# A change to a kernel

A Trainium2 kernel in raw Bass. Each change is traced through the code before it is run; then its result is given, and at the end why.

## The inputs

From the reference program:

~~~python
D_MODEL = 1024
BATCH = 1
SEQ = 512
DEPTH = 1
ATTN_HEAD_DIM = 64
ATTN_WIDTH = D_MODEL // 2
ATTN_HEADS = ATTN_WIDTH // ATTN_HEAD_DIM
GLA_HEADS = 4
GLA_VAL_WIDTH = D_MODEL // 2
GLA_KEY_WIDTH = GLA_VAL_WIDTH // 2
GLA_DK = GLA_KEY_WIDTH // GLA_HEADS
GLA_DV = GLA_VAL_WIDTH // GLA_HEADS
GLA_GATE_RANK = 16
GLA_TAU = 16.0
GLA_CHUNK = 64
MIX_WIDTH = ATTN_WIDTH + GLA_VAL_WIDTH
IN_SPLITS = (ATTN_WIDTH, ATTN_WIDTH, ATTN_WIDTH,
             GLA_KEY_WIDTH, GLA_KEY_WIDTH, GLA_VAL_WIDTH, GLA_VAL_WIDTH, 2 * GLA_GATE_RANK)
IN_WIDTH = sum(IN_SPLITS)
DILATED_BRANCHES = ((128, 1), (512, 4), (2048, 16))
HALF_SPAN = 64
T5_BUCKETS = 32
T5_MAX_DISTANCE = 1024
NEG_INF = -1e30
N_EXPERTS = 32
TOP_K = 4
D_FF = D_MODEL
SWIGLU_LIMIT = 7.0
SWIGLU_ALPHA = 1.702
MOE_BLOCK = 128
NORM_EPS = 1e-5
kernel_name = "hybrid_dilated_attn_gla_moe_encoder"
_drawn_inputs = setup_inputs
def setup_inputs(seed: int = 0) -> dict:
    key = jax.random.key(seed)
    ks = jax.random.split(key, 20)
    f32 = jnp.float32
    nrm = lambda k, shape, s: jax.random.normal(k, shape, f32) * s
    return {
        "x": nrm(ks[0], (BATCH, SEQ, D_MODEL), 1.0),
        "norm1_g": 1.0 + nrm(ks[1], (DEPTH, D_MODEL), 0.02),
        "w_in": nrm(ks[2], (DEPTH, D_MODEL, IN_WIDTH), D_MODEL ** -0.5),
        "rel_bias": nrm(ks[3], (T5_BUCKETS, ATTN_HEADS), 0.5),
        "gla_wg_fwd": nrm(ks[4], (DEPTH, GLA_GATE_RANK, GLA_KEY_WIDTH), GLA_GATE_RANK ** -0.5),
        "gla_bg_fwd": nrm(ks[5], (DEPTH, GLA_KEY_WIDTH), 0.1),
        "gla_wg_bwd": nrm(ks[6], (DEPTH, GLA_GATE_RANK, GLA_KEY_WIDTH), GLA_GATE_RANK ** -0.5),
        "gla_bg_bwd": nrm(ks[7], (DEPTH, GLA_KEY_WIDTH), 0.1),
        "gla_norm_g": 1.0 + nrm(ks[8], (DEPTH, GLA_VAL_WIDTH), 0.02),
        "w_out": nrm(ks[9], (DEPTH, MIX_WIDTH, D_MODEL), MIX_WIDTH ** -0.5),
        "norm2_g": 1.0 + nrm(ks[10], (DEPTH, D_MODEL), 0.02),
        "router_w": nrm(ks[11], (DEPTH, D_MODEL, N_EXPERTS), D_MODEL ** -0.5),
        "router_b": nrm(ks[12], (DEPTH, N_EXPERTS), 0.01),
        "moe_w1": nrm(ks[13], (DEPTH, N_EXPERTS, D_MODEL, 2 * D_FF), D_MODEL ** -0.5),
        "moe_b1": nrm(ks[14], (DEPTH, N_EXPERTS, 2 * D_FF), 0.01),
        "moe_w2": nrm(ks[15], (DEPTH, N_EXPERTS, D_FF, D_MODEL), D_FF ** -0.5),
        "moe_b2": nrm(ks[16], (DEPTH, N_EXPERTS, D_MODEL), 0.01),
        "final_g": 1.0 + nrm(ks[17], (D_MODEL,), 0.02),
    }
def setup_inputs(seed=0):
    import zlib
    import numpy as np
    out = dict(_drawn_inputs(seed))
    spreads = {}
    factors = {'moe_b1': 8.0, 'moe_b2': 8.0, 'final_g': 2.874}
    for name, (base, spread) in spreads.items():
        noise = np.random.default_rng([zlib.crc32(name.encode()), seed]).standard_normal(out[name].shape)
        drawn = base * np.exp(spread * noise) if base else spread * noise
        out[name] = __import__('jax').numpy.asarray(drawn.astype(out[name].dtype))
    for name, factor in factors.items():
        out[name] = (out[name] * factor).astype(out[name].dtype)
    return out
~~~

## The kernel

This version passes the check below. Parts that the changes do not touch are left out, as marked.

~~~python
from contextlib import ExitStack
import numpy as np
import concourse.bass as bass
from concourse import mybir
F32 = mybir.dt.float32
I32 = mybir.dt.int32
U32 = mybir.dt.uint32
ALU = mybir.AluOpType
ACT = mybir.ActivationFunctionType
AX = mybir.AxisListType
P = 128
D, SEQ = 1024, 512
NT, NK = SEQ // P, D // P
HA, DH = 8, 64
NP = HA // 2
HG, DK, DV = 4, 64, 128
# ... lines 17 to 22 left out
E, TOPK, FF = 32, 4, 1024
NF = FF // P
LIMIT, ALPHA = 7.0, 1.702
SLOTS = 96
GR = 32
NG = SLOTS // GR
NJ = P // GR
THR = (SEQ - 1) // SLOTS
# ... lines 31 to 37 stand in the diff
TW = SEQ + 3 * P
CI, CU, CO, CIO = 0, 128, 256, 384
CTH = CIO + SLOTS
CTK = CTH + THR
CJ = CTK + NT
NCF = CJ + 1
V1, V2, VB, VG, NV = 0, 8, 16, 20, 24
# ... lines 45 to 74 left out
def pre_jobs():
    jobs = [(("vec",), "v")]
# ... lines 77 to 98 left out
    jobs = [(name, e, j % 8) for j, (name, e) in enumerate(jobs)]
    ring = 0
    late = []
    for t in range(NT):
# ... lines 103 to 105 left out
        if t:
            late += [(("rank", t - 1), "v")]
        if t == NT - 1:
            late += [(("xT", t, 0), "a")]
        late += [(("wo", t, 1), "v")]
    late += [(("xT", NT - 1, 1), "v"), (("lg", NT - 1), "v"), (("rank", NT - 1), "v"), (("total",), "v")]
# ... lines 112 to 119 stand in the diff
    ctx = ExitStack()
    def sem(name):
        return ctx.enter_context(nc.semaphore(name))
    SIZE = 53208
    RING = 40960
    mem = ctx.enter_context(nc.sbuf_tensor("mem", [P, SIZE], F32))
    def view(at, *shape, parts=P, dt=F32):
        n = int(np.prod(shape))
        assert at + n <= SIZE
        a = mem[0:parts, at:at + n]
        if dt is not F32:
            a = a.bitcast(dt)
        if len(shape) == 2:
            a = a.rearrange("p (a b) -> p a b", a=shape[0])
        if len(shape) == 3:
            a = a.rearrange("p (a b c) -> p a b c", a=shape[0], b=shape[1])
        if len(shape) == 4:
            a = a.rearrange("p (a b c d) -> p a b c d", a=shape[0], b=shape[1], c=shape[2])
        return a
# ... lines 139 to 157 left out
    ST = view(o_ga, 4, NCH, DV)
# ... lines 159 to 163 left out
    at = o_qd
    def take(n):
        nonlocal at
        at += n
        return at - n
    RWs = view(take(NK * E), NK, E)
    G2 = view(take(D), D)
# ... lines 171 to 181 stand in the diff
    o_l = RING
# ... lines 183 to 188 stand in the diff
    JUNK = view(o_t, D)
    HN = [view(o_t + D * q, D) for q in range(2)]
# ... lines 191 to 226 stand in the diff
    st4 = view(take(NT), NT)
    st16 = view(take(16), NT, HG)
    mx4, den4, rden = (view(take(16), 4, NT) for _ in range(3))
    MX = view(take(NT * 8), NT, 8)
    IX = view(take(NT * 8), NT, 8, dt=U32)
    IXF = view(take(NT * TOPK), NT, TOPK)
# ... lines 233 to 249 stand in the diff
    ident = CF[:, CI:CI + P]
    ones = CF[:, CO:CO + P]
    above = CF[:, CU:CU + P]
    thr = CF[:, CTH:CTH + THR].unsqueeze(1)
    bank = [ctx.enter_context(nc.psum_tensor(f"bank{i}", [P, 512], F32)) for i in range(8)]
# ... lines 255 to 261 stand in the diff
    count, last = {"v": 0, "a": 0}, {}
    for j, (_, e, b) in enumerate(jobs):
        count[e] += 1
# ... lines 265 to 267 left out
    bank_full = sem("bank_full")
    bank_empty = {"v": sem("bank_empty_v"), "a": sem("bank_empty_a")}
    def bank_of(name):
        return bank[jobs[index[name]][2]]
    def wait_empty(eng, *names):
        most = {}
        for n in names:
            j = index[n]
            most[jobs[j][1]] = max(most.get(jobs[j][1], 0), emptied[j])
        for e, v in most.items():
            eng.wait_ge(bank_empty[e], v)
    def wait_full(eng, name):
        eng.wait_ge(bank_full, index[name] + 1)
    s_ident, s_const, s_vec, s_oh, s_rel, s_wg = (sem(n) for n in (
        "ident_loaded", "const_loaded", "vec_loaded", "onehot_loaded", "relbias_loaded", "gatew_loaded"))
    s_x = [sem(f"x{t}_loaded") for t in range(NT)]
    s_win = {k: sem(f"win_{k}_loaded") for k in ("gqk", "gz", "gv", "go", "aq", "ak", "av")}
    s_relst, s_wo, s_rw = sem("rel_stored"), sem("wout_loaded"), sem("router_loaded")
    s_tb = [sem(f"toeplitz{i}_loaded") for i in range(4)]
    s_ms = sem("pool_memset")
    ch_v, ch_a = sem("vector_chain"), sem("scalar_chain")
    s_var, s_sq, s_sd = sem("variance_ready"), sem("squares_summed"), sem("root_taken")
    s_xn = sem("x_normalized")
    s_ln, s_b, s_gd, s_ex, s_k = (sem(n) for n in (
        "gate_log_ready", "decay_sum_ready", "decay_rest_ready", "decay_exp_ready", "decayed_ready"))
    s_sig0 = sem("out_gate_sigmoid")
    s_zero = sem("score_buffer_zero")
    s_os = sem("gla_out_ready")
    s_neg, s_p, s_rd, s_pn = (sem(n) for n in (
# ... lines 297 to 307 stand in the diff
    s_used = sem("weight_slot_used")
    s_idx, s_gath, s_yst = sem("indices_copied"), sem("tokens_gathered"), sem("y_added")
    s_xt = sem("xt_ready")
    s_b1, s_b1p = sem("b1_loaded"), sem("b1_spread")
# ... lines 312 to 318 stand in the diff
    LATE = 3
    STEPS = 9
# ... lines 321 to 323 left out
    def _(sp):
        for t in range(NT):
            sp.dma_start(X[:, t, :], x[t * P:(t + 1) * P, :]).then_inc(s_x[t], 16)
# ... lines 327 to 333 left out
        sp.dma_start(CF[:, P:NCF], const_f[:, P:NCF]).then_inc(s_const, 16)
# ... lines 335 to 342 left out
        sp.dma_start(RWs, router_w.rearrange("(k p) e -> p k e", p=P)).then_inc(s_rw, 16)
        sp.dma_start(G2, bass.AP(norm2_g.tensor, 0, [[0, P], [1, D]])).then_inc(s_rw, 16)
        sp.dma_start(SEL.rearrange("p a b -> p (a b)"), const_late).then_inc(s_rw, 16)
        sp.dma_start(RB, bass.AP(router_b.tensor, 0, [[0, P], [1, E]])).then_inc(s_rw, 16)
# ... lines 347 to 353 left out
        static_w1(1, 0)
        wait_full(sp, ("gT", HG - 1))
# ... lines 356 to 375 stand in the diff
                         ).then_inc(s_w1[q][k], 16)
        def load_w2(f, e):
            sp.dma_start(W2[:, 4 * f:4 * f + 4, :],
                         w2[bass.ds(e, 1), :, :].rearrange("e (p f) n -> (e p) f n", f=NF)[:, 4 * f:4 * f + 4, :]
                         ).then_inc(s_w2[f], 16)
        with sp.Fori(0, pairs) as i:
            for q in range(2):
# ... lines 383 to 388 stand in the diff
                    load_w1(q, k, e2)
                for f in range(2):
                    sp.wait_ge(s_used, 2 * USES * i + (USES * q + NK // 2 + f + 1))
                    load_w2(f, e1)
# ... lines 393 to 406 stand in the diff
            sp.wait_ge(s_fin, t + 1)
            sp.dma_start(out[t * P:(t + 1) * P, :], XF[:, t, :]).then_inc(s_out, 16)
        sp.wait_ge(s_out, 16 * NT)
    @block.tensor
    def _(pe):
        done = [0]
        def begin(name):
            j = index[name]
            if before[j] is not None:
                wait_empty(pe, jobs[before[j]][0])
            return bank_of(name)
        def full(name, ins):
            assert index[name] == done[0], (name, jobs[done[0]])
            done[0] += 1
            ins.then_inc(bank_full, 1)
# ... lines 422 to 546 left out
        def gla_out(t):
            wait_empty(pe, ("at", t, 0), ("at", t, 1), *[("ds", i, par) for i in range(4) for par in range(2)])
            for par in range(2):
                b = begin(("o", t, par))
                r = slice(DK * par, DK * par + DK)
                for fc in range(2):
# ... lines 553 to 558 left out
                    parts = [(d, half) for d in range(2) for half in range(2)
# ... lines 560 to 587 left out
        def turned_x(t, q):
            wait_empty(pe, ("wo", t, q))
# ... lines 590 to 597 left out
            return m
        def ranks(t):
# ... lines 600 to 606 stand in the diff
            if t == 0:
                begin(("tab",))
            pe.wait_ge(s_rhs, t + 1)
            for a in range(TOPK):
                m = pe.matmul(tab[0:SLOTS, 0:2 * E], ONS[t % 2][:, a, :], RHS[t % 2][:, a, :, :],
# ... lines 612 to 615 left out
        for t in range(NT):
# ... lines 617 to 633 left out
            else:
# ... lines 635 to 642 left out
                table(t - 1).then_inc(s_tabm, 1)
# ... lines 644 to 646 left out
        b = begin(("lg", u))
        wait_empty(pe, ("xT", u, 0))
        logits(b, u, range(0, 4))
        turned_x(u, 1)
        wait_empty(pe, ("xT", u, 1))
# ... lines 652 to 658 stand in the diff
        wait_empty(pe, ("tab",))
# ... lines 660 to 677 stand in the diff
                m = pe.matmul(bank[r][GR * j:GR * (j + 1), :], XT[:, r, k, :],
                              W1[q][:, k, 512 * j:512 * (j + 1)], start=k == 0, stop=k == NK - 1)
            return m
# ... lines 681 to 692 stand in the diff
            for q in range(2):
                pe.wait_ge(s_xt, 2 * NG * i + (NG * q + NG))
                for k in range(NK - LATE):
# ... lines 696 to 699 left out
                    if k % 2:
                        m.then_inc(s_used, 1)
                pe.wait_ge(s_w1[q][NK // 2 - 1], 16 * i + 16)
                for r in range(NG):
                    for k in range(NK - LATE, NK):
                        m = hidden(q, r, k)
                        if r == NG - 1 and k % 2:
# ... lines 707 to 724 stand in the diff
        pool.memset(EPSt, EPS).then_inc(s_ms, 1)
        pool.memset(DUM, 1.0).then_inc(s_ms, 1)
        pool.memset(RX, 1.0).then_inc(s_ms, 1)
        pool.memset(WGt, 0.0).then_inc(s_ms, 1)
        pool.wait_ge(s_ms, 5)
        pool.dma_start(RX[0:E, :], rel_bias).then_inc(s_rel, 16)
        for j in range(NJ):
            pool.dma_start(WGt[GR * j:GR * j + RANK, 0, :], wg_f).then_inc(s_wg, 16)
            pool.dma_start(WGt[GR * j + RANK:GR * (j + 1), 1, :], wg_b).then_inc(s_wg, 16)
        pool.memset(MSK, 1.0).then_inc(s_ms, 1)
        pool.wait_ge(s_ms, 6)
        pool.memset(MSK[:, 0, bass.ds(0, NCH, CH)], 0.0).then_inc(s_ms, 1)
        pool.memset(MSK[:, 1, bass.ds(CH - 1, NCH, CH)], 0.0).then_inc(s_ms, 1)
        pool.wait_ge(s_b, 4)
        pool.memset(AB, 0.0).then_inc(s_zero, 1)
        def hold(n):
# ... lines 741 to 761 stand in the diff
                                      CJI.to_broadcast([P, NG]), ALU.add)
        def gather(column, copied):
            rows_of(GI, column).then_inc(s_idx, 1)
            pool.wait_ge(s_idx, copied)
            hold(NG)
            for r in range(NG):
# ... lines 768 to 799 stand in the diff
                hold(r)
                pool.indirect_dma_start(out=sum_d.ap(), out_offset=bass.IndirectOffsetOnAxis(SI[:, r:r + 1], 0),
                                        in_=YN[:, r, :], in_offset=None, bounds_check=last_row, oob_is_err=False,
                                        compute_op=ALU.add).then_inc(s_yst, 16)
            pool.wait_ge(s_yst, 48 * g + 48)
    @block.scalar
    def _(act):
        def emptied_by(ins):
            ins.then_inc(bank_empty["a"], 1)
        def plain(name, dst, scale=1.0):
# ... lines 810 to 827 left out
        for t in (2, 3):
            wait_empty(act, ("vec",))
            wait_full(act, ("nT", t, 1))
            for c in range(4):
                k = 4 + c
                ins = act.activation(NTt[:, k, t * P:(t + 1) * P], bank_of(("nT", t, 1))[:, c * P:(c + 1) * P], ACT.Copy,
                                     scale=VT[:, V1 + k:V1 + k + 1])
# ... lines 835 to 935 left out
        def top_exp(t):
            act.wait_ge(s_exg, t + 1)
            act.activation(GT[:, t, :], GT[:, t, :], ACT.Exp, accum_out=g4[:, t:t + 1]).then_inc(s_exr, 1)
        for t in range(NT):
# ... lines 940 to 944 left out
            if t == NT - 1:
                turned_x(t)
# ... lines 947 to 959 stand in the diff
            for r in range(NG):
                act.wait_ge(s_gi, NG * g + r + 1)
# ... lines 962 to 973 stand in the diff
                act.wait_ge(s_sq, NT + 2 * NT + t)
            act.activation(JUNKF, XF[:, t, :], ACT.Square, accum_out=st4[:, t:t + 1]).then_inc(s_sq, 1)
            root(2 * NT + 2 + t, st4[:, t:t + 1])
    @block.vector
    def _(v):
        chain = [0]
        def link(ins):
            chain[0] += 1
            ins.then_inc(ch_v, 1)
            v.wait_ge(ch_v, chain[0])
        def emptied_by(ins):
            ins.then_inc(bank_empty["v"], 1)
        def chunks(a):
            return a.rearrange("p (n c) -> p n c", c=CH)
        def bcast(a, n):
            return a.unsqueeze(len(a.shape)).to_broadcast([*a.shape, n])
        def inv_root(stat, nth, k):
# ... lines 991 to 998 stand in the diff
            v.tensor_scalar(XN[:, t, :], X[:, t, :], st4[:, t:t + 1], None, ALU.mult).then_inc(s_xn, 1)
        def turned_n(t, q):
            wait_full(v, ("nT", t, q))
            emptied_by(v.tensor_tensor(NTt[:, 4 * q:4 * q + 4, t * P:(t + 1) * P],
# ... lines 1003 to 1010 stand in the diff
        turned_n(1, 0)
        normalized(3)
# ... lines 1013 to 1065 left out
        def states(i):
# ... lines 1067 to 1071 left out
            for q, n in enumerate(order):
                add = bank_of(("ds", i, n % 2))[:, (n // 2) * DV:(n // 2 + 1) * DV]
                to = n - 1 if back else n + 1
                if q == 0:
                    ins = v.tensor_copy(ST[:, i, to, :], add)
                else:
                    ins = v.scalar_tensor_tensor(ST[:, i, to, :], ST[:, i, n, :], EG[:, i, n:n + 1], add,
# ... lines 1079 to 1108 left out
        def masked(t):
            for par in range(2):
# ... lines 1111 to 1113 left out
                for fc in range(2):
                    ins = v.copy_predicated(
# ... lines 1116 to 1145 left out
        io = CF[:, CIO:CIO + E]
        slots = CF[:, CIO:CIO + SLOTS].unsqueeze(1).to_broadcast([P, TOPK, SLOTS])
        v.tensor_copy(EMAP[:, 0:E], CF[0:1, CIO:CIO + E]).then_inc(ch_v, 1)
        v.tensor_copy(CJI, CF[:, CJ:CJ + 1]).then_inc(ch_v, 1)
        chain[0] += 2
        def added(t, n):
            wait_full(v, ("wo", t, n))
            emptied_by(v.tensor_tensor(X[:, t, n * 512:(n + 1) * 512], bank_of(("wo", t, n))[:, :],
                                       X[:, t, n * 512:(n + 1) * 512], ALU.add))
        def variance(t):
            v.wait_ge(s_sq, NT + 2 * t + 2)
            v.tensor_scalar(st4[:, t:t + 1], ssq[:, t, 0:1], ssq[:, t, 1:2], 1.0 / D, ALU.add, ALU.mult).then_inc(s_var, 1)
        def inverse(t):
            v.wait_ge(s_sd, NT + 2 + t)
            v.reciprocal(st4[:, t:t + 1], st4[:, t:t + 1]).then_inc(s_rs, 1)
        def turned_x(t):
            wait_full(v, ("xT", t, 1))
            emptied_by(v.tensor_copy(HT[t % 2][:, 4:8, :], bank_of(("xT", t, 1))[:, :].rearrange("p (a b) -> p a b", b=P)))
# ... lines 1164 to 1185 stand in the diff
            link(v.tensor_tensor(ONS[t % 2], bcast(RA[:, TOPK * t:TOPK * (t + 1)], SLOTS), slots, ALU.is_equal))
# ... lines 1187 to 1202 stand in the diff
                top4(t - 1)
# ... lines 1204 to 1210 stand in the diff
                inverse(t)
        u = NT - 1
        turned_x(u)
# ... lines 1214 to 1220 stand in the diff
        link(v.tensor_reduce(NB, CMP, AX.X, ALU.add))
        link(v.tensor_tensor_scan(BE, ones[:, 0:E], NB, 0.0, ALU.mult, ALU.add))
        link(v.tensor_scalar(PAIR, CF[0:1, CIO:CIO + HALF], 2.0, BE[0:1, E - 1:E], ALU.mult, ALU.is_lt))
        link(v.tensor_reduce(PN, PAIR, AX.X, ALU.add))
        link(v.tensor_scalar(EMAP[:, N_PAIRS:N_PAIRS + 1], PN, float(E // 2 - 1), None, ALU.add))
        v.tensor_scalar(EMAP[:, N_BLOCKS:N_BLOCKS + 1], PN, 2.0, float(E), ALU.mult, ALU.add).then_inc(s_emap, 1)
        wait_full(v, ("tab",))
        emptied_by(v.tensor_copy(T96, bank_of(("tab",))[0:SLOTS, 0:2 * E]))
        wait_full(v, ("rep",))
# ... lines 1230 to 1271 stand in the diff
            steps = [0]
            def step(ins):
                steps[0] += 1
                ins.then_inc(ch_v, 1)
                v.wait_ge(ch_v, STEPS * g + before_loop + steps[0])
            v.wait_ge(s_b1p, g + 1)
            def clamp(r):
                if r < NG - 1:
                    v.wait_ge(s_hf, 2 * g + r + 1)
                else:
                    v.wait_ge(s_used, USES * g + NK // 2)
# ... lines 1283 to 1289 left out
            def swiglu(r):
                v.wait_ge(s_sig, NG * g + r + 1)
                v.tensor_tensor(ACTV[:, r, :], HB[:, r, 1:512:2], SGM[:, r, :], ALU.mult).then_inc(s_act, 1)
                v.wait_ge(s_act, NG * g + r + 1)
                v.transpose(ATT[:, r, :, :], ACTV[:, r, :].rearrange("p (i f) -> p f i", f=NF)).then_inc(s_at, 1)
            for r in range(NG):
# ... lines 1296 to 1301 stand in the diff
            st = st4[:, t:t + 1]
            v.tensor_scalar(st, st, 1.0 / D, EPS, ALU.mult, ALU.add).then_inc(s_var, 1)
            v.wait_ge(s_sd, 2 * NT + 2 + t)
            v.reciprocal(st, st).then_inc(s_sum, 1)
            v.wait_ge(s_sum, t + 1)
            v.scalar_tensor_tensor(XF[:, t, :], XF[:, t, :], st, FG, ALU.mult, ALU.mult).then_inc(s_fin, 1)
# ... lines 1308 to 1333 left out
~~~

## The check

Each version is built for the chip and then run in the instruction-level simulator with its race detector on. The run must end, and the outputs must be finite and agree with the reference within bounds. A version can fail by a data race, a semaphore race, a deadlock, NaN or inf, wrong values, a read of memory that it has not written, or a refusal by the build. The simulator fills memory that was never written with NaN and refuses most reads of bytes that still belong to an earlier tile. The race detector takes semaphore waits and drains, with what follows from them, as order. Queue order serves between TensorE's matmuls and transposes, except in the row-tile case below; on another engine it does not order a compute instruction's write after an earlier compute instruction's read, whatever the distance. It also counts as data races, when nothing orders them, two engines on one PSUM bank and 32-partition quadrant, reads included; two matmuls from different row tiles of one tiling mode into one bank and quadrant; and two Pool instructions in which different Q7 cores both read or both write the same 16 partitions, the cores being counted from each operand's start partition. A wait on an engine's compute instruction covers its earlier compute instructions. Most reads of SBUF or PSUM bytes last written under another tensor's name are refused, padding included.

## Change 1, to the kernel above

~~~diff
--- before.py
+++ after.py
@@ -31,7 +31,8 @@
 MAXO = SEQ * TOPK // (SLOTS + 1)
 HALF = (MAXO + 1) // 2
 OC = 24
-COLS = E + OC
+OV_COLS = E * THR
+COLS = E + OV_COLS + 1
 PAD = 4096
 NEG = -1e30
 REL = 1024
@@ -112,8 +113,7 @@
     for name, e in late:
         jobs.append((name, e, ring % 7))
         ring += 1
-    jobs += [(("tab",), "v", 7), (("rep",), "v", ring % 7), (("gmT",), "a", (ring + 1) % 7)]
-    jobs += [(("b2", t, n), "v", 2 * t + n) for t in range(NT) for n in range(2)]
+    jobs += [(("tab",), "v", 7), (("rep",), "v", ring % 7)]
     return jobs
 def encoder_block(nc, x, norm1_g, norm2_g, bg_f, bg_b, gla_g, w_in, rel_bias, wg_f, wg_b, w_out, router_w, router_b,
                   w1, b1, w2, b2, final_g, const_f, const_late, const_i, const_rel, out):
@@ -171,11 +171,11 @@
     SEL = view(take(NG * P), NG, P)
     RHS = [view(take(2 * TOPK * E), TOPK, E, 2) for _ in range(2)]
     ONS = [view(take(TOPK * SLOTS), TOPK, SLOTS) for _ in range(2)]
-    LG = view(take(NT * E), NT, E)
+    OHT = [view(take(TOPK * E), TOPK, E) for _ in range(2)]
+    LG = view(take(E), E)
     OHV = view(take(TOPK * E), TOPK, E)
-    GM = view(take(NT * E), NT, E)
     MSEL = view(take(NT * E), NT, E)
-    MSUM = view(take(NT * E), NT, E)
+    MSUM = [view(take(E), E) for _ in range(2)]
     JUNK2 = view(take(512), 512)
     assert at <= o_ks, at
     X = view(RING, NT, D)
@@ -183,6 +183,7 @@
     HB = view(o_l, NG, 2 * FF // NJ)
     SGM = view(o_l + 1536, NG, FF // NJ)
     ACTV = view(o_l + 2304, NG, FF // NJ)
+    YB = view(o_l + 2304, NG, D // NJ)
     ATT = view(o_l + 3072, NG, NF, GR)
     o_t = RING + 4096
     TB = view(o_t, 4, TW)
@@ -191,36 +192,31 @@
     HT = [view(o_t + 2048 + NK * P * q, NK, P) for q in range(2)]
     XG = view(o_t, NG, D // NJ)
     XT = view(o_t + 768, NG, NK, GR)
-    YN = view(o_t + 1536, NG, D // NJ)
-    TAB, TABI = view(o_t + 2304, NG, COLS, 2), view(o_t + 2304, NG, COLS, 2, dt=I32)
-    GMT = view(o_t + 3072, SEQ, parts=E)
-    at = o_t + 3584
+    at = o_t + 4096
+    TAB = view(at, NG, COLS, 2)
+    TABI = view(take(2 * NG * COLS), NG, COLS, 2, dt=I32)
     T96 = view(take(2 * E), 2 * E, parts=SLOTS)
     CMP = view(take(E * THR), E, THR)
-    NB, BE, BS = (view(take(E), E) for _ in range(3))
+    NB, BE = view(take(E), E), view(take(E), E)
     PAIR = view(take(HALF), HALF, parts=1)
     PN = view(take(1), 1, parts=1)
-    OVC = view(take(NT * TOPK * THR), NT * TOPK, THR)
-    OV, SA, CA, NO = (view(take(NT * TOPK), NT * TOPK) for _ in range(4))
-    EF = view(take(OC), OC, parts=1)
-    assert at <= o_t + 4096
-    at = o_t + 4096
-    OHT = view(take(NT * TOPK * E), NT, TOPK, E)
-    o_b2 = take(D)
-    B2R = view(o_b2, D, parts=E)
-    OHB = view(o_b2, NT, TOPK, E)
-    EC = view(o_b2, OC, E, parts=1)
+    EF, EM = view(take(OC), OC, parts=1), view(take(OC), OC, parts=1)
+    YN = view(o_t + 2048, NG, D // NJ)
+    EC = view(o_t + 2816, OC, E, parts=1)
+    assert at <= o_t + 4 * TW + 2048, at
+    at = o_t + 4 * TW + 2048
     o_av = o_t + 4 * TW
     AV = view(o_av, NT, 512)
     MSK = view(o_av, 2, 512)
-    assert at == o_av + 2048
     o_wg, o_zt, o_gz = take(512), take(512), take(256)
     WGt, ZT = view(o_wg, 2, 256), view(o_zt, SEQ)
     win["gz"] = view(o_gz, NK, 32)
     SQT = view(o_zt, SEQ)
     B1Q, B1T = view(o_wg, 2 * FF // NJ), view(o_zt, 2 * FF // NJ)
+    B2Q, B2T = view(o_gz, D // NJ), view(o_t + 1536, D // NJ)
     CF = view(take(NCF), NCF)
-    CIt = view(take(2 * P), 2 * P, dt=I32)
+    o_ci = take(2 * P)
+    CIt = view(o_ci, 2 * P, dt=I32)
     VT = view(take(NV), NV)
     EG = view(take(32), 4, NCH)
     ssq = view(take(NT * 2), NT, 2)
@@ -233,17 +229,22 @@
     GT = view(take(NT * TOPK), NT, TOPK)
     g4 = view(take(NT), NT)
     RA = view(take(NT * TOPK), NT * TOPK)
-    o_pay = take(NT * TOPK * 2)
-    PAY, PAYI = view(o_pay, NT * TOPK, 2), view(o_pay, NT * TOPK, 2, dt=I32)
     CJI = view(take(1), 1, dt=I32)
-    DST = view(take(NT * TOPK), NT * TOPK, dt=I32)
-    EMAP = view(take(64), 64, parts=1, dt=I32)
     RB = view(take(E), E)
-    held = view(take(3 + NG), 3 + NG)
+    held = view(take(3 + NG + NT), 3 + NG + NT)
     GI, SI = (view(take(NG), NG, dt=I32) for _ in range(2))
     GTC = view(take(NG), NG)
-    EPSt, DUM = view(take(1), 1), view(take(2), 2)
+    EPSt, DUM = view(take(1), 1), view(take(4), 4)
     assert at <= SIZE, at
+    at = o_ci
+    o_pay = take(NT * TOPK * 2)
+    PAY, PAYI = view(o_pay, NT, TOPK, 2), view(o_pay, NT, TOPK, 2, dt=I32)
+    DST = view(take(NT * TOPK), NT * TOPK, dt=I32)
+    OVC = view(take(TOPK * THR), TOPK, THR)
+    OV, SA, NO = (view(take(TOPK), TOPK) for _ in range(3))
+    EMAP = view(take(64), 64, parts=1, dt=I32)
+    CMAP = view(take(E + OC), E + OC, parts=1, dt=I32)
+    assert at <= o_ci + 2 * P, at
     XF = view(0, NT, D)
     FG = view(4096, D)
     JUNKF = view(5120, D)
@@ -255,7 +256,7 @@
     rel_d = nc.dram_tensor("rel_d", [HA, REL], F32)
     hn_d = nc.dram_tensor("hn_d", [SEQ, D], F32)
     sum_d = nc.dram_tensor("sum_d", [SEQ * NJ, D // NJ], F32)
-    tab_d = nc.dram_tensor("tab_d", [SLOTS * OC, 2], I32)
+    tab_d = nc.dram_tensor("tab_d", [SLOTS * OV_COLS, 2], I32)
     jobs = pre_jobs()
     index = {name: j for j, (name, _, _) in enumerate(jobs)}
     emptied, before = [], []
@@ -297,11 +298,11 @@
         "row_max_ready", "probs_ready", "denominators_inverted", "probs_normalized"))
     s_rs = sem("inverse_root_ready")
     s_rwg = sem("router_scaled")
-    s_hx, s_hn, s_hst = sem("x_by_root_ready"), sem("h_ready"), [sem(f"h{t}_stored") for t in range(NT)]
+    s_hx, s_hn, s_hst = sem("x_by_norm2_ready"), sem("h_ready"), [sem(f"h{t}_stored") for t in range(NT)]
     s_dt, s_exg, s_exr = sem("choices_ready"), sem("top_logits_ready"), sem("top_exp_ready")
-    s_rhs, s_tabm, s_gm = sem("table_operands_ready"), sem("table_tile_added"), sem("gates_by_expert_ready")
+    s_rhs, s_tabm = sem("table_operands_ready"), sem("table_tile_added")
     s_tabr, s_acc0 = sem("table_ready"), sem("residual_stored")
-    s_emap, s_pay = sem("expert_map_ready"), sem("overflow_entries_ready")
+    s_emap, s_cmap, s_pay = sem("block_count_ready"), sem("block_maps_ready"), sem("overflow_entries_ready")
     s_tz, s_ov, s_ovl = sem("overflow_table_zero"), sem("overflow_stored"), sem("overflow_loaded")
     s_w1 = [[sem(f"w1_{'ab'[q]}{k}_loaded") for k in range(NK // 2)] for q in range(2)]
     s_w2 = [sem(f"w2_half{f}_loaded") for f in range(2)]
@@ -312,7 +313,7 @@
     s_hf, s_sig, s_act = sem("hidden_full"), sem("sigmoid_ready"), sem("act_ready")
     s_gi, s_gc, s_si = sem("glu_input_ready"), sem("gates_copied"), sem("rows_ready")
     s_at, s_yf, s_yn = sem("act_t_ready"), sem("y_full"), sem("y_ready")
-    s_b2 = sem("b2_loaded")
+    s_b2, s_b2p, s_yb = sem("b2_loaded"), sem("b2_spread"), sem("y_with_b2_ready")
     s_yl = [sem(f"sum{t}_loaded") for t in range(NT)]
     s_fin, s_out, s_fg, s_sum = sem("final_ready"), sem("out_stored"), sem("final_g_loaded"), sem("final_chain")
     USES = NK // 2 + 2
@@ -356,20 +357,28 @@
         static_w1(1, 1)
         sp.wait_ge(s_tz, 16)
         sp.dma_start(B1Q[::GR, :], b1[0, :].rearrange("(j n) -> j n", j=NJ)).then_inc(s_b1, 16)
-        sp.dma_start(B2R, b2).then_inc(s_b2, 16)
+        sp.dma_start(B2Q[::GR, :], b2[0, :].rearrange("(j n) -> j n", j=NJ)).then_inc(s_b2, 16)
+        rows = sum_d.ap().rearrange("(t p j) n -> t p (j n)", p=P, j=NJ)
+        for t in range(NT):
+            sp.wait_ge(s_hn, t + 1)
+            sp.dma_start(hn_d[t * P:(t + 1) * P, :], HN[t % 2]).then_inc(s_hst[t], 16)
+            sp.dma_start(rows[t], X[:, t, :]).then_inc(s_acc0, 16)
         wait_full(sp, ("wo", NT - 1, 1))
         for f in range(2):
             sp.dma_start(W2[:, 4 * f:4 * f + 4, :],
                          w2[0].rearrange("(p f) n -> p f n", f=NF)[:, 4 * f:4 * f + 4, :]).then_inc(s_w2[f], 16)
+        sp.wait_ge(s_gath, 16 * NG)
         static_w1(1, 3)
-        wait_full(sp, ("gmT",))
         wait_empty(sp, ("rep",))
-        sp.wait_ge(s_hn, NT)
+        sp.wait_ge(s_pay, NT)
         static_w1(1, 2)
-        sp.wait_ge(s_emap, 2)
+        sp.wait_ge(s_emap, 1)
+        sp.wait_ge(s_cmap, 1)
         pairs = sp.value_load(EMAP[0:1, N_PAIRS:N_PAIRS + 1], min_val=E // 2 - 1, max_val=E // 2 - 1 + HALF)
         def load_b1(e):
             sp.dma_start(B1Q[::GR, :], b1[bass.ds(e, 1), :].rearrange("e (j n) -> (e j) n", j=NJ)).then_inc(s_b1, 16)
+        def load_b2(e):
+            sp.dma_start(B2Q[::GR, :], b2[bass.ds(e, 1), :].rearrange("e (j n) -> (e j) n", j=NJ)).then_inc(s_b2, 16)
         def load_w1(q, k, e):
             sp.dma_start(W1[q][:, 2 * k:2 * k + 2, :],
                          w1[bass.ds(e, 1), :, :].rearrange("e (p k) n -> (e p) k n", k=NK)[:, 2 * k:2 * k + 2, :]
@@ -383,6 +392,8 @@
                 e1 = sp.value_load(EMAP[0:1, bass.ds(2 * i + (q + 1), 1)], min_val=0, max_val=E - 1)
                 sp.wait_ge(s_b1p, 2 * i + (q + 1))
                 load_b1(e1)
+                sp.wait_ge(s_b2p, 2 * i + (q + 1))
+                load_b2(e1)
                 e2 = sp.value_load(EMAP[0:1, bass.ds(2 * i + (q + 2), 1)], min_val=0, max_val=E - 1)
                 for k in range(NK // 2):
                     sp.wait_ge(s_used, 2 * USES * i + (USES * q + k + 1))
@@ -393,14 +404,17 @@
         e1 = sp.value_load(EMAP[0:1, bass.ds(2 * pairs + 1, 1)], min_val=0, max_val=E - 1)
         sp.wait_ge(s_b1p, 2 * pairs + 1)
         load_b1(e1)
+        sp.wait_ge(s_b2p, 2 * pairs + 1)
+        load_b2(e1)
         for f in range(2):
             sp.wait_ge(s_used, 2 * USES * pairs + (NK // 2 + f + 1))
             load_w2(f, e1)
         sp.wait_ge(s_b1p, 2 * pairs + 2)
         sp.dma_start(B1Q[::GR, :], b1[0, :].rearrange("(j n) -> j n", j=NJ)).then_inc(s_b1, 16)
+        sp.wait_ge(s_b2p, 2 * pairs + 2)
+        sp.dma_start(B2Q[::GR, :], b2[0, :].rearrange("(j n) -> j n", j=NJ)).then_inc(s_b2, 16)
         sp.dma_start(FG, bass.AP(final_g.tensor, 0, [[0, P], [1, D]])).then_inc(s_fg, 16)
         sp.wait_ge(s_yst, 96 * pairs + 96)
-        rows = sum_d.ap().rearrange("(t p j) n -> t p (j n)", p=P, j=NJ)
         for t in range(NT):
             sp.dma_start(XF[:, t, :], rows[t]).then_inc(s_yl[t], 16)
         for t in range(NT):
@@ -600,7 +614,7 @@
             pe.wait_ge(s_dt, t + 1)
             b = begin(("rank", t))
             if t:
-                pe.matmul(b[:, 0:E], ones, MSUM[:, t, :] if t > 1 else MSEL[:, 0, :], start=True, stop=False)
+                pe.matmul(b[:, 0:E], ones, MSUM[t - 2] if t > 1 else MSEL[:, 0, :], start=True, stop=False)
             full(("rank", t), pe.matmul(b[:, 0:E], above, MSEL[:, t, :], start=t == 0, stop=True))
         tab = bank_of(("tab",))
         def table(t):
@@ -652,7 +666,7 @@
         full(("lg", u), logits(b, u, range(4, NK)))
         ranks(u)
         b = begin(("total",))
-        pe.matmul(b[:, 0:E], ones, MSUM[:, u, :], start=True, stop=False)
+        pe.matmul(b[:, 0:E], ones, MSUM[u - 2], start=True, stop=False)
         full(("total",), pe.matmul(b[:, 0:E], ones, MSEL[:, u, :], start=False, stop=True))
         full(("tab",), table(u))
         b = begin(("rep",))
@@ -660,18 +674,6 @@
         for g in range(NG):
             m = pe.matmul(b[:, g * 2 * E:(g + 1) * 2 * E], SEL[0:SLOTS, g, :], T96, start=True, stop=True)
         full(("rep",), m)
-        pe.wait_ge(s_gm, NT)
-        b = begin(("gmT",))
-        for t in range(NT):
-            m = pe.transpose(b[0:E, t * P:(t + 1) * P], GM[:, t, :], ident)
-        full(("gmT",), m)
-        wait_empty(pe, ("gmT",))
-        pe.wait_ge(s_b2, 16)
-        for t in range(NT):
-            for n in range(2):
-                b = begin(("b2", t, n))
-                full(("b2", t, n), pe.matmul(b[:, :], GMT[:, t * P:(t + 1) * P], B2R[:, n * 512:(n + 1) * 512],
-                                             start=True, stop=True))
         assert done[0] == len(jobs)
         def hidden(q, r, k):
             for j in range(NJ):
@@ -681,12 +683,12 @@
         def product(r, f2):
             for c in range(2):
                 for j in range(NJ):
-                    m = pe.matmul(bank[3 + r // 2][GR * j:GR * (j + 1), 256 * (r % 2):256 * (r % 2 + 1)],
+                    m = pe.matmul(bank[3 + r][GR * j:GR * (j + 1), 0:256],
                                   ATT[:, r, 2 * f2 + c, :], W2[:, 2 * f2 + c, 256 * j:256 * (j + 1)],
-                                  start=f2 == 0 and c == 0 and r != 1, stop=f2 == NF // 2 - 1 and c == 1,
+                                  start=f2 == 0 and c == 0, stop=f2 == NF // 2 - 1 and c == 1,
                                   skip_group_check=True)
             return m
-        wait_empty(pe, ("b2", 0, 0), ("b2", 0, 1), ("b2", 1, 0))
+        wait_empty(pe, ("rep",))
         pe.wait_ge(s_emap, 1)
         pairs = pe.value_load(EMAP[0:1, N_PAIRS:N_PAIRS + 1], min_val=E // 2 - 1, max_val=E // 2 - 1 + HALF)
         with pe.Fori(0, pairs + 1) as i:
@@ -707,18 +709,17 @@
                             m.then_inc(s_used, 1)
                     if r < NG - 1:
                         m.then_inc(s_hf, 1)
-                for f in range(2):
-                    for r in range(NG):
-                        if f == 0:
-                            pe.wait_ge(s_at, 2 * NG * i + (NG * q + r + 1))
-                        if r == 0:
-                            pe.wait_ge(s_w2[f], 32 * i + (16 * q + 16))
-                        product(r, 2 * f)
-                        m = product(r, 2 * f + 1)
-                        if r == 2:
-                            m.then_inc(s_used, 1)
-                        if f == 1 and r == 1:
-                            m.then_inc(s_yf, 1)
+                for r, f in ((0, 0), (1, 0), (0, 1), (2, 0), (1, 1), (2, 1)):
+                    if f == 0:
+                        pe.wait_ge(s_at, 2 * NG * i + (NG * q + r + 1))
+                    if r == 0:
+                        pe.wait_ge(s_w2[f], 32 * i + (16 * q + 16))
+                    product(r, 2 * f)
+                    m = product(r, 2 * f + 1)
+                    if r == 2:
+                        m.then_inc(s_used, 1)
+                    elif f == 1:
+                        m.then_inc(s_yf, 1)
     @block.gpsimd
     def _(pool):
         pool.memset(held, 0.0).then_inc(s_ms, 1)
@@ -741,21 +742,12 @@
             pool.tensor_tensor(held[:, 2 + n:3 + n], held[:, 0:1], held[:, 1:2], ALU.add)
         wait_full(pool, ("gate", 3))
         pool.memset(B1Q, 0.0).then_inc(s_ms, 1)
-        pool.wait_ge(s_ms, 9)
-        pool.dma_start(tab_d.ap().rearrange("(s c) v -> s (c v)", s=SLOTS), B1Q[0:SLOTS, 0:2 * OC].bitcast(I32)).then_inc(s_tz, 16)
+        pool.memset(B2Q, 0.0).then_inc(s_ms, 1)
+        pool.wait_ge(s_ms, 10)
+        pool.dma_start(tab_d.ap().rearrange("(s c) v -> s (c v)", s=SLOTS), B1Q[0:SLOTS, 0:2 * OV_COLS].bitcast(I32)).then_inc(s_tz, 16)
         pool.wait_ge(s_tz, 16)
         last_row = pool.to_reg(SEQ * NJ - 1)
-        last_entry = pool.to_reg(SLOTS * OC - 1)
-        pool.wait_ge(s_rw, 64)
-        for t in range(NT):
-            pool.wait_ge(s_rs, t + 1)
-            if t >= 2:
-                pool.wait_ge(s_hst[t - 2], 16)
-            pool.tensor_scalar(HN[t % 2], X[:, t, :], st4[:, t:t + 1], None, ALU.mult).then_inc(s_hx, 1)
-            pool.wait_ge(s_hx, t + 1)
-            pool.tensor_tensor(HN[t % 2], HN[t % 2], G2, ALU.mult).then_inc(s_hn, 1)
-            pool.wait_ge(s_hn, t + 1)
-            pool.dma_start(hn_d[t * P:(t + 1) * P, :], HN[t % 2]).then_inc(s_hst[t], 16)
+        last_entry = pool.to_reg(SLOTS * OV_COLS - 1)
         quarters = hn_d.ap().rearrange("t (j n) -> (t j) n", j=NJ)
         def rows_of(dst, column):
             return pool.tensor_tensor(dst, TABI[:, :, column, 0:1].rearrange("p a b c -> p (a b c)"),
@@ -768,32 +760,53 @@
                 pool.indirect_dma_start(out=XG[:, r, :], out_offset=None, in_=quarters,
                                         in_offset=bass.IndirectOffsetOnAxis(GI[:, r:r + 1], 0),
                                         bounds_check=last_row, oob_is_err=False).then_inc(s_gath, 16)
-        for t in range(NT):
-            pool.wait_ge(s_hst[t], 16)
+        def normed(t):
+            for n in range(2):
+                half = slice(n * 512, (n + 1) * 512)
+                wait_empty(pool, ("wo", t, n))
+                pool.tensor_tensor(HN[t % 2][:, half], X[:, t, half], G2[:, half], ALU.mult).then_inc(s_hx, 1)
+        def overflow(t):
+            pool.wait_ge(s_pay, t + 1)
+            hold(NG + 1 + t)
+            for a in range(TOPK):
+                pool.indirect_dma_start(out=tab_d.ap(), out_offset=bass.IndirectOffsetOnAxis(DST[:, TOPK * t + a:TOPK * t + a + 1], 0),
+                                        in_=PAYI[:, t, a, :], in_offset=None, bounds_check=last_entry,
+                                        oob_is_err=False).then_inc(s_ov, 16)
+        pool.wait_ge(s_rw, 64)
+        normed(0)
+        normed(1)
+        overflow(0)
+        pool.wait_ge(s_hst[0], 16)
+        normed(2)
+        overflow(1)
+        pool.wait_ge(s_hst[1], 16)
+        normed(3)
+        overflow(2)
+        pool.memset(TABI[:, :, COLS - 1, :], 0).then_inc(s_idx, 1)
+        pool.wait_ge(s_hst[2], 16)
         pool.memset(XG, 0.0).then_inc(s_idx, 1)
+        pool.wait_ge(s_hst[3], 16)
         pool.wait_ge(s_tabr, 1)
-        gather(slice(0, 1), 2)
+        gather(slice(0, 1), 3)
         pool.wait_ge(s_xt, NG)
-        gather(slice(1, 2), 3)
-        pool.wait_ge(s_pay, 1)
-        hold(0)
-        for a in range(NT * TOPK):
-            pool.indirect_dma_start(out=tab_d.ap(), out_offset=bass.IndirectOffsetOnAxis(DST[:, a:a + 1], 0),
-                                    in_=PAYI[:, a, :], in_offset=None, bounds_check=last_entry,
-                                    oob_is_err=False).then_inc(s_ov, 16)
+        gather(slice(1, 2), 4)
+        overflow(3)
         pool.wait_ge(s_ov, 16 * NT * TOPK)
         for j in range(NJ):
-            pool.dma_start(TABI[GR * j:GR * (j + 1), :, E:COLS, :],
+            pool.dma_start(TABI[GR * j:GR * (j + 1), :, E:COLS - 1, :],
                            tab_d.ap().rearrange("(g i c) v -> i g c v", g=NG, i=GR)).then_inc(s_ovl, 16)
         pool.wait_ge(s_ovl, 16 * NJ)
-        pool.wait_ge(s_acc0, 16)
+        pool.wait_ge(s_cmap, 1)
+        pool.wait_ge(s_acc0, 16 * NT)
         pool.wait_ge(s_emap, 1)
         blocks = pool.value_load(EMAP[0:1, N_BLOCKS:N_BLOCKS + 1], min_val=E, max_val=E + 2 * HALF)
         with pool.Fori(0, blocks) as g:
-            pool.tensor_copy(GTC, TAB[:, :, bass.ds(g, 1), 1:2].rearrange("p a b c -> p (a b c)")).then_inc(s_gc, 1)
-            rows_of(SI, bass.ds(g, 1)).then_inc(s_si, 1)
+            column = pool.value_load(CMAP[0:1, bass.ds(g, 1)], min_val=0, max_val=COLS - 1)
+            pool.tensor_copy(GTC, TAB[:, :, bass.ds(column, 1), 1:2].rearrange("p a b c -> p (a b c)")).then_inc(s_gc, 1)
+            rows_of(SI, bass.ds(column, 1)).then_inc(s_si, 1)
+            column = pool.value_load(CMAP[0:1, bass.ds(g + 2, 1)], min_val=0, max_val=COLS - 1)
             pool.wait_ge(s_xt, NG * g + 2 * NG)
-            gather(bass.ds(g + 2, 1), g + 4)
+            gather(bass.ds(column, 1), g + 5)
             pool.wait_ge(s_si, g + 1)
             for r in range(NG):
                 pool.wait_ge(s_yn, NG * g + r + 1)
@@ -947,13 +960,12 @@
                 act.activation(DUM[:, 0:1], DUM[:, 1:2], ACT.Sqrt)
             squares(t, 1)
             root(NT + 2 + t, st4[:, t:t + 1], EPSt)
-        act.activation(DUM[:, 0:1], DUM[:, 1:2], ACT.Exp)
+            act.wait_ge(s_hx, 2 * t + 2)
+            act.wait_ge(s_rs, t + 1)
+            act.activation(HN[t % 2], HN[t % 2], ACT.Copy, scale=st4[:, t:t + 1]).then_inc(s_hn, 1)
+        act.activation(DUM[:, 2:3], DUM[:, 1:2], ACT.Exp)
         top_exp(NT - 1)
-        wait_full(act, ("gmT",))
-        emptied_by(act.activation(GMT, bank_of(("gmT",))[0:E, :], ACT.Copy))
-        wait_empty(act, ("b2", NT - 1, 1))
-        act.dma_start(sum_d.ap().rearrange("(t p j) n -> p t (j n)", p=P, j=NJ), X).then_inc(s_acc0, 16)
-        act.activation(DUM[:, 0:1], DUM[:, 1:2], ACT.Sigmoid)
+        act.activation(DUM[:, 3:4], DUM[:, 1:2], ACT.Sigmoid)
         act.wait_ge(s_emap, 1)
         blocks = act.value_load(EMAP[0:1, N_BLOCKS:N_BLOCKS + 1], min_val=E, max_val=E + 2 * HALF)
         with act.Fori(0, blocks) as g:
@@ -962,12 +974,8 @@
                 act.activation(SGM[:, r, :], HB[:, r, 0:512:2], ACT.Sigmoid, scale=ALPHA).then_inc(s_sig, 1)
             act.wait_ge(s_gc, g + 1)
             for r in range(NG):
-                if r < 2:
-                    act.wait_ge(s_yf, g + 1)
-                else:
-                    act.wait_ge(s_used, USES * g + USES)
-                act.activation(YN[:, r, :], bank[3 + r // 2][:, 256 * (r % 2):256 * (r % 2 + 1)], ACT.Copy,
-                               scale=GTC[:, r:r + 1]).then_inc(s_yn, 1)
+                act.wait_ge(s_yb, NG * g + r + 1)
+                act.activation(YN[:, r, :], YB[:, r, :], ACT.Copy, scale=GTC[:, r:r + 1]).then_inc(s_yn, 1)
         for t in range(NT):
             act.wait_ge(s_yl[t], 16)
             if t:
@@ -991,8 +999,6 @@
             v.tensor_scalar(stat, stat, 1.0 / k, EPS, ALU.mult, ALU.add).then_inc(s_var, 1)
             v.wait_ge(s_sd, nth)
             link(v.reciprocal(stat, stat))
-        wait_full(v, ("vec",))
-        emptied_by(v.tensor_copy(VT, bank_of(("vec",))[:, 0:NV]))
         def normalized(t):
             v.wait_ge(s_sq, t + 1)
             inv_root(st4[:, t:t + 1], t + 1, D)
@@ -1003,8 +1009,10 @@
                                        bank_of(("nT", t, q))[:, :].rearrange("p (a b) -> p a b", b=P),
                                        bcast(VT[:, V1 + 4 * q:V1 + 4 * q + 4], P), ALU.mult))
         normalized(0)
+        wait_full(v, ("vec",))
+        emptied_by(v.tensor_copy(VT, bank_of(("vec",))[:, 0:NV]))
+        normalized(1)
         wait_empty(v, ("vec",))
-        normalized(1)
         turned_n(0, 0)
         turned_n(0, 1)
         normalized(2)
@@ -1164,22 +1172,22 @@
         def top4(t):
             wait_full(v, ("lg", t))
             v.wait_ge(s_rs, t + 1)
-            emptied_by(v.scalar_tensor_tensor(LG[:, t, :], bank_of(("lg", t))[:, 0:E], st4[:, t:t + 1], RB,
+            emptied_by(v.scalar_tensor_tensor(LG, bank_of(("lg", t))[:, 0:E], st4[:, t:t + 1], RB,
                                               ALU.mult, ALU.add))
             wait_empty(v, ("lg", t))
-            link(v.max(MX[:, t, :], LG[:, t, :]))
-            link(v.max_index(IX[:, t, :], MX[:, t, :], LG[:, t, :]))
+            link(v.max(MX[:, t, :], LG))
+            link(v.max_index(IX[:, t, :], MX[:, t, :], LG))
             link(v.tensor_copy(IXF[:, t, :], IX[:, t, 0:TOPK]))
-            link(v.tensor_tensor(OHT[:, t, :, :], bcast(IXF[:, t, :], E), io.unsqueeze(1).to_broadcast([P, TOPK, E]),
+            link(v.tensor_tensor(OHT[t % 2], bcast(IXF[:, t, :], E), io.unsqueeze(1).to_broadcast([P, TOPK, E]),
                                  ALU.is_equal))
-            v.tensor_reduce(MSEL[:, t, :], OHT[:, t, :, :].rearrange("p k e -> p e k"), AX.X, ALU.add).then_inc(s_dt, 1)
+            v.tensor_reduce(MSEL[:, t, :], OHT[t % 2].rearrange("p k e -> p e k"), AX.X, ALU.add).then_inc(s_dt, 1)
             v.tensor_scalar(GT[:, t, :], MX[:, t, 0:TOPK], MX[:, t, 0:1], None, ALU.subtract).then_inc(s_exg, 1)
             if t >= 2:
                 v.wait_ge(s_tabm, t - 1)
-            v.tensor_scalar(RHS[t % 2][:, :, :, 0], OHT[:, t, :, :], CF[:, CTK + t:CTK + t + 1], None, ALU.mult)
+            v.tensor_scalar(RHS[t % 2][:, :, :, 0], OHT[t % 2], CF[:, CTK + t:CTK + t + 1], None, ALU.mult)
         def slotted(t):
             wait_full(v, ("rank", t))
-            emptied_by(v.tensor_tensor(OHV, OHT[:, t, :, :],
+            emptied_by(v.tensor_tensor(OHV, OHT[t % 2],
                                        bank_of(("rank", t))[:, 0:E].unsqueeze(1).to_broadcast([P, TOPK, E]), ALU.mult))
             wait_empty(v, ("rank", t))
             link(v.tensor_reduce(RA[:, TOPK * t:TOPK * (t + 1)], OHV, AX.X, ALU.add))
@@ -1187,16 +1195,20 @@
             v.wait_ge(s_exr, t + 1)
             link(v.reciprocal(g4[:, t:t + 1], g4[:, t:t + 1]))
             link(v.tensor_scalar(GT[:, t, :], GT[:, t, :], g4[:, t:t + 1], None, ALU.mult))
-            v.tensor_tensor(RHS[t % 2][:, :, :, 1], OHT[:, t, :, :], bcast(GT[:, t, :], E), ALU.mult).then_inc(s_rhs, 1)
-        def by_expert(t):
-            if t < NT - 1:
-                v.wait_ge(s_dt, t + 1)
-                if t:
-                    ins = v.tensor_tensor(MSUM[:, t + 1, :], MSUM[:, t, :] if t > 1 else MSEL[:, 0, :], MSEL[:, t, :],
-                                          ALU.add)
-                    link(ins)
-            v.wait_ge(s_rhs, t + 1)
-            v.tensor_reduce(GM[:, t, :], RHS[t % 2][:, :, :, 1].rearrange("p k e -> p e k"), AX.X, ALU.add).then_inc(s_gm, 1)
+            v.tensor_tensor(RHS[t % 2][:, :, :, 1], OHT[t % 2], bcast(GT[:, t, :], E), ALU.mult).then_inc(s_rhs, 1)
+        def overflowing(t):
+            if 0 < t < NT - 1:
+                link(v.tensor_tensor(MSUM[t - 1], MSUM[0] if t > 1 else MSEL[:, 0, :], MSEL[:, t, :], ALU.add))
+            rank = RA[:, TOPK * t:TOPK * (t + 1)]
+            v.tensor_copy(PAYI[:, t, :, 0], CF[:, CTK + t:CTK + t + 1].to_broadcast([P, TOPK])).then_inc(ch_v, 1)
+            v.tensor_copy(PAY[:, t, :, 1], GT[:, t, :]).then_inc(ch_v, 1)
+            chain[0] += 2
+            link(v.tensor_tensor(OVC, bcast(rank, THR), thr.to_broadcast([P, TOPK, THR]), ALU.is_ge))
+            link(v.tensor_reduce(OV, OVC, AX.X, ALU.add))
+            link(v.scalar_tensor_tensor(SA, rank, float(OV_COLS), IXF[:, t, :], ALU.mult, ALU.add))
+            link(v.scalar_tensor_tensor(SA, OV, float(E - SLOTS * OV_COLS), SA, ALU.mult, ALU.add))
+            link(v.tensor_scalar(NO, OV, 0.0, 1.0e6, ALU.is_equal, ALU.mult))
+            v.scalar_tensor_tensor(DST[:, TOPK * t:TOPK * (t + 1)], SA, -float(E), NO, ALU.add, ALU.add).then_inc(s_pay, 1)
         for t in range(NT):
             if t:
                 turned_x(t - 1)
@@ -1204,7 +1216,7 @@
             added(t, 0)
             if t:
                 slotted(t - 1)
-                by_expert(t - 1)
+                overflowing(t - 1)
             added(t, 1)
             variance(t)
             if t < NT - 1:
@@ -1214,7 +1226,6 @@
         inverse(u)
         top4(u)
         slotted(u)
-        by_expert(u)
         wait_full(v, ("total",))
         emptied_by(v.tensor_tensor(CMP, bcast(bank_of(("total",))[:, 0:E], THR), thr.to_broadcast([P, E, THR]), ALU.is_gt))
         wait_empty(v, ("total",))
@@ -1230,42 +1241,32 @@
         rows = bank_of(("rep",))[:, 0:NG * 2 * E].rearrange("p (g e v) -> p g e v", g=NG, v=2)
         v.tensor_copy(TABI[:, :, 0:E, 0], rows[:, :, :, 0]).then_inc(s_tabr, 1)
         emptied_by(v.tensor_copy(TAB[:, :, 0:E, 1], rows[:, :, :, 1]))
-        def added_b2(t, n):
-            wait_full(v, ("b2", t, n))
-            emptied_by(v.tensor_tensor(X[:, t, n * 512:(n + 1) * 512], bank_of(("b2", t, n))[:, :],
-                                       X[:, t, n * 512:(n + 1) * 512], ALU.add))
         def next_tokens(n):
             v.wait_ge(s_b1, 16 * n)
             v.wait_ge(s_gath, 16 * NG * n)
             for r in range(NG):
                 v.transpose(XT[:, r, :, :], XG[:, r, :].rearrange("p (i k) -> p k i", k=NK)).then_inc(s_xt, 1)
             v.stream_shuffle(B1T, B1Q, [0] * GR).then_inc(s_b1p, 1)
-        v.wait_ge(s_hn, NT)
-        added_b2(0, 0)
-        added_b2(0, 1)
-        added_b2(1, 0)
+        overflowing(u)
         next_tokens(1)
-        for t, n in ((1, 1), (2, 0), (2, 1), (3, 0), (3, 1)):
-            added_b2(t, n)
-        link(v.tensor_tensor(BS, BE, NB, ALU.subtract))
-        link(v.tensor_tensor(OHB, OHT, BS.unsqueeze(1).unsqueeze(1).to_broadcast([P, NT, TOPK, E]), ALU.mult))
-        link(v.tensor_reduce(CA.rearrange("p (t k) -> p t k", t=NT), OHB, AX.X, ALU.add))
-        link(v.tensor_tensor(OVC, bcast(RA, THR), thr.to_broadcast([P, NT * TOPK, THR]), ALU.is_ge))
-        link(v.tensor_reduce(OV, OVC, AX.X, ALU.add))
-        link(v.scalar_tensor_tensor(SA, OV, -float(SLOTS), RA, ALU.mult, ALU.add))
-        link(v.scalar_tensor_tensor(CA, CA, -1.0, OV, ALU.add, ALU.add))
-        link(v.scalar_tensor_tensor(CA, SA, float(OC), CA, ALU.mult, ALU.add))
-        link(v.tensor_scalar(NO, OV, 0.0, 1.0e6, ALU.is_equal, ALU.mult))
-        link(v.tensor_tensor(DST, CA, NO, ALU.add))
-        entries, entries_i = (a.rearrange("p (t k) v -> p t k v", t=NT) for a in (PAY, PAYI))
-        link(v.tensor_copy(entries_i[:, :, :, 0], bcast(CF[:, CTK:CTK + NT], TOPK)))
-        v.tensor_copy(entries[:, :, :, 1], GT).then_inc(s_pay, 1)
+        v.wait_ge(s_b2, 16)
+        v.stream_shuffle(B2T, B2Q, [0] * GR).then_inc(s_b2p, 1)
         ends = BE[0:1, :].unsqueeze(1).to_broadcast([1, OC, E])
-        link(v.tensor_tensor(EC, ends, bcast(CF[0:1, CIO:CIO + OC], E), ALU.is_le))
+        numbers = CF[0:1, CIO:CIO + OC]
+        v.tensor_copy(CMAP[:, 0:E], CF[0:1, CIO:CIO + E]).then_inc(ch_v, 1)
+        chain[0] += 1
+        link(v.tensor_tensor(EC, ends, bcast(numbers, E), ALU.is_le))
         link(v.tensor_reduce(EF, EC, AX.X, ALU.add))
-        v.tensor_scalar(EMAP[:, E:E + OC], EF, float(E - 1), None, ALU.min).then_inc(s_emap, 1)
-        v.wait_ge(s_acc0, 16)
-        v.wait_ge(s_emap, 1)
+        link(v.tensor_tensor(EC, EC, NB[0:1, :].unsqueeze(1).to_broadcast([1, OC, E]), ALU.mult))
+        link(v.tensor_reduce(EM, EC, AX.X, ALU.add))
+        link(v.tensor_tensor(EM, numbers, EM, ALU.subtract))
+        link(v.scalar_tensor_tensor(EM, EM, float(E), EF, ALU.mult, ALU.add))
+        link(v.tensor_scalar(EMAP[:, E:E + OC], EF, float(E - 1), None, ALU.min))
+        link(v.tensor_scalar(EF, EF, float(E), 1.0e4, ALU.is_ge, ALU.mult))
+        link(v.scalar_tensor_tensor(EM, EM, float(E), EF, ALU.add, ALU.add))
+        v.tensor_scalar(CMAP[:, E:E + OC], EM, float(COLS - 1), None, ALU.min).then_inc(s_cmap, 1)
+        v.wait_ge(s_acc0, 16 * NT)
+        v.wait_ge(s_cmap, 1)
         blocks = v.value_load(EMAP[0:1, N_BLOCKS:N_BLOCKS + 1], min_val=E, max_val=E + 2 * HALF)
         before_loop = chain[0]
         with v.Fori(0, blocks) as g:
@@ -1296,6 +1297,17 @@
                 clamp(r)
                 swiglu(r)
             next_tokens(g + 2)
+            v.wait_ge(s_b2, 16 * g + 32)
+            for r in range(NG):
+                if r < 2:
+                    v.wait_ge(s_yf, 2 * g + r + 1)
+                else:
+                    v.wait_ge(s_used, USES * g + USES)
+                v.tensor_tensor(YB[:, r, :], bank[3 + r][:, 0:256], B2T,
+                                ALU.add).then_inc(s_yb, 1)
+            v.wait_ge(s_yb, NG * g + NG)
+            v.tensor_copy(DUM[:, 0:1], DUM[:, 1:2])
+            v.stream_shuffle(B2T, B2Q, [0] * GR).then_inc(s_b2p, 1)
             assert steps[0] == STEPS
         def final_norm(t):
             v.wait_ge(s_sq, NT + 2 * NT + t + 1)
~~~

### Trace

1. Hunks in order.
- Constants: OV_COLS = E*THR, COLS = E+OV_COLS+1.
- pre_jobs: "gmT" and "b2" jobs go.
- Views: OHT and MSUM become pairs, LG single, GM goes. YB lies on ACTV, TAB moves to o_t+4096, YN to o_t+2048, B2Q to o_gz, B2T to o_t+1536. PAY, DST, EMAP and CMAP go into CIt.
- tab_d grows. Semaphores s_cmap, s_b2p, s_yb are new.
- SP: stores of HN and X, b2 loads, new waits before `static_w1(1, 3)` and `(1, 2)`.
- PE: MSUM indices, gmT/b2 blocks gone, product in bank[3+r], new (r, f) order.
- Pool: normed, overflow, CMAP columns.
- ACT: HN scaled in place, YN from YB.
- Vector: vec copy moved, overflowing per tile, block maps, YB.

2. Space. THR = 511//96 = 5, OV_COLS = 160, COLS = 193, MAXO = 2048//97 = 21, HALF = 11. From o_t+4096: 1158+64+160+64+11+1+48 = 1506, so 5602 against 3584+2048 = 5632. o_qd: 256+1024+384+512+768+256+32+128+128+64+512 = 4064, against 4096 for the old list, which fitted. CIt: 32+16+20+12+64+56 = 200 of 256. The tail of `mem` loses 112 and gains 6. All fit.

3. Are the CIt bytes free when `EMAP[:, 0:E]` is written? The copy_predicated calls and lines 1116 to 1145 are left out. What shows is that gla_out on PE waits for ("at", t, par) to be emptied, and the EMAP writes stand after the whole unseen stretch. The exact wait that orders this write after the last CIt read is not printed; it stays a residual risk.

4. normed and HN. Tile 0: Pool waits wo(0,0) and wo(0,1), and increments s_hx to 2; ACT waits `s_hx, 2 * t + 2` and s_rs 1; SP waits s_hn 1 and stores. Tile 2 rewrites HN[0] after s_hst[0]. Tile 3 needs s_hx 8 and s_hst[1]. The X store follows the same s_hn, hence both added(t, n). Pool's `s_rw, 64` covers G2. The old wait on s_rs before HN has moved to ACT, where st4 is read.

5. Is there a cycle? overflow(0) waits s_pay 1, given by vector at t=1 after slotted(0), which needs top_exp(0). squares(1, 1) on ACT needs added(1,1), later than slotted(0), so top_exp(0) must already precede it in the passing order. overflow(1) before normed(3) needs s_pay 2 from vector t=2, which needs nothing of normed(3). HN(3) precedes top_exp(3) on ACT, and HN(3) needs only s_rs 4, given by inverse(u) before slotted(u). SP reaches `s_gath, 16 * NG` after all HN stores, and the gather needs s_tabr, not SP's later loads. No cycle.

6. Ranks. MSUM[0] = MSEL0+MSEL1 at t=1, MSUM[1] = MSUM[0]+MSEL2 at t=2. ranks(2) reads MSUM[0], ranks(3) and total read MSUM[1]. overflowing(1) is in vector trip t=2, before top4(2) in trip 3 raises s_dt to 3. The dropped wait on s_dt is replaced through `wait_full(v, ("rank", t))`, as that matmul waited s_dt. OHT[t % 2] is rewritten two tiles later, after the links of overflowing, whose waits cover the earlier reads. LG is rewritten after linked max_index.

7. Overflow addresses. Wanted: (rank-96·OV)·160 + (OV-1)·32 + e. The code gives rank·160 + e + OV·(32-15360) - 32. With OV = 5 the column is at most 159. With OV = 0, 1e6 exceeds last_entry 15359. The zero fill is B1Q[0:96, 0:320], within 512 columns; s_ms is 5+1+2+1+1 = 10. hold reaches held[:, 9:10] of 10.

8. Columns. For c below the overflow count, EM = (c - start)·32 + EF + 32, matching the layout; beyond it EF = 32 adds 1e4 and the min gives 192, the column that Pool zeroes. That column gives the same zero entries as an empty table slot. Index g+2 is at most 53+2 = 55 of CMAP's 56. s_idx: two memsets, then 3, 4, g+5. The TABI memset comes after s_pay 3, so after wo(3,0) was emptied and attention had consumed AV.

9. b2 counts. Before the loop: one load, one shuffle. Trip g=0 waits s_b2 32; SP's load for block 1 waited s_b2p 1. Middle g: the load waits s_b2p g+1, raised at the end of trip g-1. The last trip g = 2·pairs+1 wants 2·pairs+3 loads: 1+2·pairs+1+1. The shuffle into B2T follows `v.wait_ge(s_yb, NG * g + NG)`. Its next read follows s_b2, which follows s_b2p. Partition 32j+i gets quarter j of b2, as W2's column split 256·j asks; the gate then multiplies y+b2, replacing the removed gate·b2 product.

10. PE order. Block g: (0,0), (1,0), (0,1), (2,0), (1,1), (2,1). The s_used at (2,0) comes when all f=0 products are issued, the one at (2,1) last. s_yf counts r=0 then r=1, matched by 2g+r+1. Each r has its own bank 3 to 5 with `start=f2 == 0 and c == 0` per quadrant, so one accumulation group per bank and quadrant. The Trainium skill's PSUM page warns that two engines on one bank and quadrant collide. PE's next write to bank[3+r] waits s_at of the next block, issued on vector after the YB reads; vector reads bank 3 only after (0,1). For the first block, `wait_empty(pe, ("rep",))` takes the last vector count, tab included.

11. YB over ACTV. YB[r] is written after s_yf (or s_used), hence after PE waited s_at for r, so the transposes had read ACTV[r]. In the next block ACTV is written after s_sig, whose sigmoid follows ACT's YN reads. YN is rewritten only after s_gc, which Pool raises after s_yst. The vector's YB add has one PSUM input and one SBUF input, which the PSUM page allows.

12. Reuse around o_t. XG (0 to 768) is cleared after s_hst[2]. XT and B2T come after s_gath 48, hence after s_hst[3]. HB, SGM and ATT over X wait for s_acc0 64. `static_w1(1, 2)` follows s_pay 4, which through s_exr and ACT's HN(3) covers G2's readers. DUM column 0, shared by ACT and vector, is ordered by s_sd.

13. Moved vec copy: normalized(0) does not read VT, and wait_empty still precedes turned_n. No early reader appears.

14. Weighing: no fault was found in the printed lines. The riskiest new access is YB over ACTV, closed by `v.wait_ge(s_yf, 2 * g + r + 1)` and s_sig; the CIt reuse rests partly on unseen lines. The forecast is a pass.

Verdict before the run: it passes the check (chance of passing: 82 in 100).

### Result

The version passed the check. It also gave the right result on a Trainium2 chip.

## Why change 1 passed

A near version failed with a data race:

~~~text
PsumBankConflict: PSUM bank conflict (core 0): PE WRITE(bank3) and the earlier DVE READ(bank3) both use PSUM bank 3, partitions 0-31, and nothing orders them: the earlier instruction is DVE instruction #409 and engine PE is only synchronized with DVE instructions through #404.
Prior Instruction I-3320 : DVE TensorTensor wait:S[y_full]>=R[DVE_tmp_3227] out=[dt.float32@mem_set+43264:[[53208, 128], [1, 256]]] in=[dt.float32@bank3_set:[[512, 128], [1, 256]], dt.float32@mem_set+46592:[[53208, 128], [1, 256]]] op=AluOpType.add  update:S[y_with_b2_ready]++1
[cut]
~~~

From that version to this one:

~~~diff
--- before.py
+++ after.py
@@ -684,7 +684,7 @@
             for c in range(2):
                 for j in range(NJ):
-                    m = pe.matmul(bank[3 + r // 2][GR * j:GR * (j + 1), 256 * (r % 2):256 * (r % 2 + 1)],
+                    m = pe.matmul(bank[3 + r][GR * j:GR * (j + 1), 0:256],
                                   ATT[:, r, 2 * f2 + c, :], W2[:, 2 * f2 + c, 256 * j:256 * (j + 1)],
-                                  start=f2 == 0 and c == 0 and r != 1, stop=f2 == NF // 2 - 1 and c == 1,
+                                  start=f2 == 0 and c == 0, stop=f2 == NF // 2 - 1 and c == 1,
                                   skip_group_check=True)
             return m
@@ -1304,6 +1304,8 @@
                 else:
                     v.wait_ge(s_used, USES * g + USES)
-                v.tensor_tensor(YB[:, r, :], bank[3 + r // 2][:, 256 * (r % 2):256 * (r % 2 + 1)], B2T,
+                v.tensor_tensor(YB[:, r, :], bank[3 + r][:, 0:256], B2T,
                                 ALU.add).then_inc(s_yb, 1)
+            v.wait_ge(s_yb, NG * g + NG)
+            v.tensor_copy(DUM[:, 0:1], DUM[:, 1:2])
             v.stream_shuffle(B2T, B2Q, [0] * GR).then_inc(s_b2p, 1)
             assert steps[0] == STEPS
~~~

The easiest place to break is PSUM bank 3 inside one block. PE issues the products as (0,0), (1,0), (0,1), (2,0), (1,1), (2,1). `m.then_inc(s_yf, 1)` after (0,1) frees vector to read r=0, while (1,1) still has to be written and PE waits for no vector read before it.

In this version `bank[3 + r]` puts r=0 in bank 3 and r=1 in bank 4, so that overlap touches different banks.

The near version used `bank[3 + r // 2]`, which puts both in bank 3. Its message names a PE write and a DVE read of bank 3 in partitions 0-31. The read is r=0: it waits on y_full and its output offset 43264 is RING + 2304, the start of YB. PE is synchronized through #404. Counting back from #409 over the shuffle and three XT transposes, #404 is likely the last `s_at` transpose of that block, so the write is likely (1,1).

The rule comes from the message and the PSUM page: disjoint columns do not separate two engines in one bank and quadrant. Between blocks, the next `s_at` follows the YB reads on vector.

The second hunk also orders the B2T rewrite after its reads; no run shown here lacks that wait alone.

The trace in hindsight. The forecast was right. Step 10 decided it: it gives each r "its own bank 3 to 5" and says vector reads bank 3 only after (0,1), which is the separation that the near version lacked. Step 9 closed the B2T rewrite by the `s_yb` wait.

One clause is false: step 5 says that HN(3) "needs only s_rs 4", while ACT also waits `s_hx` 8 for it, as step 4 says. The conclusion of step 5 stands, since normed(3) waits for s_pay 2 and s_hst[1], and neither depends on HN(3).

Step 3 left the CIt bytes open and step 5 inferred the place of top_exp(0), both over left-out lines. The pass settles those two doubts for the checker, and the chip run gave the right result.

To carry over. When a change lets one engine read a PSUM result while TensorE still issues other products, list which bank each remaining product writes; a result released early needs a bank (or quadrant) that none of them touches, since separate columns are not enough.
